# Decoder layer with convolution, state-space, cross-attention and MLP branches

A Trainium2 kernel in Tile, and a series of changes to it. Each change is traced through the code, then its result is given.

The kernel transposes 256 prompt and 64 sample tokens to feature-major form, normalises them and keeps them as high and low F32R halves, so that each projection is three matmuls per weight block. Weights stream through `raw` tiles, which `split_w` cuts into `wh` and `wl`, and the products accumulate in `pm` banks, while `px` banks carry transposes and small matmuls. The input projection feeds a state-space branch, cross-attention and a gated convolution, whose gated outputs are summed in `acc` before the MLP. Small steps are queued with `later` and emitted by `tick` inside `project`, which mixes them with the weight stream. The framework derives all semaphores from tile accesses, and a tile gets its slot at its first write, after the earlier tile there has been released.

## The inputs

The reference program's inputs, by name, type and shape:

~~~text
x_prompt: float32 [1, 256, 2048]
x_sample: float32 [8, 8, 2048]
mem_prompt: float32 [1, 256, 2048]
cache_mem_k: float32 [1, 8, 256, 4, 128]
cache_mem_v: float32 [1, 8, 256, 4, 128]
state_conv_a: float32 [1, 8, 2, 2048]
state_conv_b: float32 [1, 8, 3, 6144]
state_ssm: float32 [1, 8, 64, 64, 128]
norm_mix_pre: float32 [1, 2048]
norm_mix_post: float32 [1, 2048]
norm_mlp_pre: float32 [1, 2048]
norm_mlp_post: float32 [1, 2048]
norm_mem: float32 [1, 2048]
w_in: float32 [1, 2048, 23104]
conv_a_w: float32 [1, 3, 2048]
w_out_a: float32 [1, 2048, 2048]
conv_b_w: float32 [1, 4, 6144]
conv_b_bias: float32 [1, 6144]
dt_bias: float32 [1, 64]
a_log: float32 [1, 64]
d_skip: float32 [1, 64]
ssm_norm_w: float32 [1, 4096]
w_out_b: float32 [1, 4096, 2048]
w_mem_kv: float32 [1, 2048, 1024]
w_out_x: float32 [1, 512, 2048]
w_o: float32 [1, 2048, 2048]
w_ff1: float32 [1, 2048, 8192]
w_ff2: float32 [1, 8192, 2048]
~~~

## The kernel

This version passes the check below. Parts that the changes do not touch are left out, as marked.

~~~python
import heapq
from contextlib import ExitStack
import concourse.bass as bass
import concourse.tile as tile
from concourse import mybir
from concourse.masks import make_identity
from concourse._compat import with_exitstack
F32 = mybir.dt.float32
F32R = mybir.dt.float32r
AF = mybir.ActivationFunctionType
ALU = mybir.AluOpType
AX = mybir.AxisListType
PSUM = bass.MemoryType.PSUM
DRAM = bass.MemoryType.DRAM
P = 128
D = 2048
KD = D // P
NP = 256
NB = 8
NS = 8
TS = NB * NS
T = NP + TS
GR = 8
HG = 8
NST = 128
NM = 256
XH = 4
DFF = 8192
EPS = 1e-6
C_B, C_C, C_H = 0, 2048, 4096
C_Z = 6144
C_XBC = 10240
C_DT = 16384
C_Q = 16448
C_GA, C_GB, C_GX = 16960, 19008, 21056
@with_exitstack
def kernel_body(
    ctx: ExitStack,
    tc: tile.TileContext,
    x_prompt, x_sample, mem_prompt, cache_mem_k, cache_mem_v, state_conv_a, state_conv_b,
    state_ssm, norm_mix_pre, norm_mix_post, norm_mlp_pre, norm_mlp_post, norm_mem, w_in,
    conv_a_w, w_out_a, conv_b_w, conv_b_bias, dt_bias, a_log, d_skip, ssm_norm_w, w_out_b,
    w_mem_kv, w_out_x, w_o, w_ff1, w_ff2,
    y_prompt, y_sample, new_k, new_v, new_ca_p, new_cb_p, new_ssm_p, new_ca_s, new_cb_s, new_ssm_s,
):
    nc = tc.nc
    V, S, G, TE = nc.vector, nc.scalar, nc.gpsimd, nc.tensor
    const = ctx.enter_context(tc.tile_pool(name="const", bufs=1))
    wp = ctx.enter_context(tc.tile_pool(name="wp", bufs=3))
    pa = ctx.enter_context(tc.tile_pool(name="pa", bufs=1))
    dram = ctx.enter_context(tc.tile_pool(name="dram", bufs=1, space=DRAM))
    pm = ctx.enter_context(tc.tile_pool(name="pm", bufs=4, space=PSUM))
    px = ctx.enter_context(tc.tile_pool(name="px", bufs=4, space=PSUM))
    def mm():
        return pm.tile([P, 512], F32, name="mm")
    def ax():
        return px.tile([P, 512], F32, name="ax")
    def kview(w):
        return w.rearrange("(k p) c -> p k c", p=P)
    WIN = kview(w_in[0])
    WOA, WOB, WOX, WO = kview(w_out_a[0]), kview(w_out_b[0]), kview(w_out_x[0]), kview(w_o[0])
    WF1, WF2, WKV = kview(w_ff1[0]), kview(w_ff2[0]), kview(w_mem_kv[0])
    due, clock, order = [], [0], [0]
    def later(n, f):
        order[0] += 1
        heapq.heappush(due, (clock[0] + n, order[0], f))
    def tick():
        clock[0] += 1
        while due and due[0][0] <= clock[0]:
            heapq.heappop(due)[2]()
    def flush():
        while due:
            clock[0] = max(clock[0], due[0][0])
            heapq.heappop(due)[2]()
    def wchunk(view, k0, nk, c0, cols):
        with tc.high_priority():
            raw = wp.tile([P, nk, cols], F32, name="raw", bufs=4)
            nc.sync.dma_start(raw, view[:, k0:k0 + nk, c0:c0 + cols])
            return split_w(raw, nk, cols)
    def split_w(raw, nk, cols, pool=wp, tag="w"):
        wh = pool.tile([P, nk, cols], F32R, name=tag + "h", bufs=3)
        wl = pool.tile([P, nk, cols], F32R, name=tag + "l", bufs=3)
        S.activation(wh, raw, AF.Copy)
        V.tensor_tensor(wl, raw, wh.bitcast(F32), ALU.subtract)
        return wh, wl
    def mm3(out, wh, wl, xh, xl, first, last):
        TE.matmul(out, wh, xh, start=first, stop=False)
        TE.matmul(out, wh, xl, start=False, stop=False)
        TE.matmul(out, wl, xh, start=False, stop=last)
    def project(view, k0, kt, c0, cols, xh, xl):
        nm = cols // P
        outs = [mm() for _ in range(nm)]
        nk = min(1024 // cols, kt)
        for kb in range(0, kt, nk):
            tick()
            wh, wl = wchunk(view, k0 + kb, nk, c0, cols)
            for m in range(nm):
                for k in range(nk):
                    kk = kb + k
                    ms = slice(m * P, (m + 1) * P)
                    mm3(outs[m][:, 0:T], wh[:, k, ms], wl[:, k, ms], xh(kk), xl(kk), kk == 0, kk == kt - 1)
        return outs
    def slots(pool, ids, dt, pre="a"):
        return [pool.tile([P, 4, T], dt, name=f"{pre}{i}") for i in ids]
    def at(tiles):
        return lambda k: tiles[k // 4][:, k % 4, :]
    ident = const.tile([P, P], F32, name="ident")
    make_identity(nc, ident)
    eps = const.tile([P, 1], F32, name="eps")
    G.memset(eps, EPS)
    ones = const.tile([P, P], F32, name="ones")
    G.memset(ones, 1.0)
    def triangle(name, strict, n=P, block=0, out=None):
        m = const.tile([n, n], F32, name=name) if out is None else out
# ... lines 115 to 120 left out
        if block:
            same_block(mv, n // 8, 8)
        return m
    def same_block(mv, nb, inner):
        G.affine_select(out=mv, in_=mv, pattern=[[-8, nb], [0, inner]], compare_op=ALU.is_ge, fill=0.0, base=0, channel_multiplier=1)
        G.affine_select(out=mv, in_=mv, pattern=[[8, nb], [0, inner]], compare_op=ALU.is_ge, fill=0.0, base=7, channel_multiplier=-1)
    cmask = const.tile([P, 3, P], F32, name="cmask")
# ... lines 128 to 130 left out
    bstrict = const.tile([TS, 2, TS], F32, name="bstrict")
# ... lines 132 to 134 left out
    bones = const.tile([TS, NB], F32, name="bones")
    G.memset(bones, 1.0)
    same_block(bones.unsqueeze(2), NB, 1)
    bdup = const.tile([P, NB], F32, name="bdup")
    bd2 = const.tile([P, NB], F32, name="bd2")
# ... lines 140 to 142 left out
    for cmp_base, sign in ((-64, 1), (71, -1)):
        G.affine_select(out=bd2, in_=bd2, pattern=[[-8 * sign, NB]], compare_op=ALU.is_ge, fill=0.0, base=cmp_base, channel_multiplier=sign)
    G.tensor_tensor(bdup, bdup, bd2, ALU.add)
    G.memset(cmask[:, 1, :], 1.0)
    G.tensor_copy(cmask[:, 2, :], tri)
    vec = const.tile([P, 4, P], F32, name="vec")
    def vcol(t, i):
        return vec[:, t, i:i + 1]
    g_pre = lambda m: vcol(0, m)
    g_post = lambda m: vcol(0, 16 + m)
# ... lines 153 to 159 left out
    prevb = const.tile([P, 48, 24], F32, name="prevb")
    preva = const.tile([P, 16, 16], F32, name="preva")
    rbc = const.tile([P, T], F32, name="rbc")
    xT_d = dram.tile([P, 16, T], F32, name="xT_d")
    ac_d = dram.tile([64, T], F32, name="ac_d")
    x_p, x_s = x_prompt[0], x_sample.rearrange("b s d -> (b s) d")
    def rstd(dst, src, n):
        S.activation(dst, src, AF.Sqrt, bias=eps[0:dst.shape[0], :], scale=1.0 / n)
        V.reciprocal(dst, dst)
    xh = slots(pa, range(0, 4), F32R)
    xl = slots(pa, range(4, 8), F32R)
    XH, XL = at(xh), at(xl)
    with tc.tile_pool(name="x0", bufs=1, reuse_waits="tile") as p0:
        xt = [p0.tile([P, D], F32, name=f"xt{i}") for i in range(3)]
        toks = [(0, x_p[0:P], P), (1, x_p[P:2 * P], P), (2, x_s, TS)]
        parts = [(2, 0, D), (0, 0, D), (1, 0, D // 2), (1, D // 2, D)]
        with tc.high_priority():
            for i, c, d in parts:
                nc.sync.dma_start(xt[i][0:toks[i][2], c:d], toks[i][1][:, c:d])
        vr = p0.tile([P, 4, P], F32, name="vr")
        V.memset(vr[96:128, 2, :], 0.0)
        V.memset(vr[32:64, 3, :], 0.0)
        V.memset(vr[64:128, 3, :], 0.0)
        row = lambda a: a.rearrange("a (m p) -> (a m) p", p=P)
        q = nc.scalar
        for i, g in enumerate((norm_mix_pre, norm_mix_post, norm_mlp_pre, norm_mlp_post, norm_mem)):
            q.dma_start(vr[16 * i:16 * i + 16, 0, :], row(g))
        q.dma_start(vr[80:128, 0, :], row(conv_a_w[0]))
        q.dma_start(vr[0:96, 1, :], row(conv_b_w[0, 0:2]))
        q.dma_start(vr[96:128, 1, :], row(ssm_norm_w))
        q.dma_start(vr[0:96, 2, :], row(conv_b_w[0, 2:4]))
        q.dma_start(vr[0:48, 3, :], row(conv_b_bias))
        ss = p0.tile([P, 4], F32, name="ss")
        junk = p0.tile([P, D], F32, name="junk")
        S.activation(ss[:, 3:4], eps, AF.Sqrt)
        for j, (i, c, d) in enumerate(parts):
            n = toks[i][2]
            S.activation(junk[0:n, c:d], xt[i][0:n, c:d], AF.Square, accum_out=ss[0:n, j:j + 1])
        V.tensor_tensor(ss[:, 2:3], ss[:, 2:3], ss[:, 3:4], ALU.add)
        rps = ax()
        for j, i in ((0, 2), (1, 0), (2, 1)):
            n = toks[i][2]
            rstd(ss[0:n, j:j + 1], ss[0:n, j:j + 1], D)
            dg = p0.tile([P, P], F32, name=f"dg{i}")
            V.tensor_scalar(dg[0:n, 0:n], ident[0:n, 0:n], ss[0:n, j:j + 1], None, ALU.mult)
            TE.matmul(rps[:, i * P:i * P + n], ones[0:n, :], dg[0:n, 0:n], start=True, stop=True)
        V.tensor_copy(rbc, rps[:, 0:T])
        vps = ax()
        for i in range(4):
            TE.transpose(vps[:, i * P:(i + 1) * P], vr[:, i, :], ident)
        S.activation(vec, vps.rearrange("p (a b) -> p a b", b=P), AF.Copy)
        xT = p0.tile([P, 16, T], F32, name="xT")
        for m in range(16):
            ps = mm()
            for i, _, n in toks:
                TE.transpose(ps[:, i * P:i * P + n], xt[i][0:n, m * P:(m + 1) * P], ident[0:n, 0:n])
            S.activation(xT[:, m, :], ps[:, 0:T], AF.Copy)
        for m in range(16):
            t = p0.tile([P, T], F32, name="t", bufs=3)
            V.scalar_tensor_tensor(t, xT[:, m, :], g_pre(m), rbc, ALU.mult, ALU.mult)
            h, l = XH(m), XL(m)
            S.activation(h, t, AF.Copy)
            (G if m % 3 == 2 else V).tensor_tensor(l, t, h.bitcast(F32), ALU.subtract)
        nc.gpsimd.dma_start(xT_d, xT)
        def columns(pool, tag, kb, starts):
            raw = wp.tile([P, 4, 2 * P], F32, name="raw", bufs=4)
            for u, c in enumerate(starts):
                w = 2 * P // len(starts)
                nc.sync.dma_start(raw[:, :, u * w:(u + 1) * w], WIN[:, kb:kb + 4, c:c + w])
            return split_w(raw, 4, 2 * P, pool, tag)
        first = [mm() for _ in range(4)]
        for kb in range(0, 16, 4):
            ws = [columns(wp, "w", kb, (C_XBC + 32 * P, C_XBC + 40 * P)), columns(p0, "j", kb, (C_XBC,))]
            for k in range(4):
                kk = kb + k
                for m, ps in enumerate(first):
                    wh, wl = ws[m // 2]
                    ms = slice((m % 2) * P, (m % 2 + 1) * P)
                    mm3(ps[:, 0:T], wh[:, k, ms], wl[:, k, ms], XH(kk), XL(kk), kk == 0, kk == 15)
        sbv = state_conv_b[0].rearrange("b k c -> (b k) c")
        for f0 in (32, 0, 16):
            sb = p0.tile([48, D], F32, name="sb")
            q.dma_start(sb[0:24, :], sbv[:, f0 * P:(f0 + 16) * P])
            ps = ax()
            for f in range(16):
                TE.transpose(ps[:, f * 24:(f + 1) * 24], sb[0:24, f * P:(f + 1) * P], ident[0:24, 0:24])
            V.tensor_copy(prevb[:, f0:f0 + 16, :], ps[:, 0:384].rearrange("p (f r) -> p f r", r=24))
            if f0 == 32:
                q.dma_start(sb[32:48, :], state_conv_a[0].rearrange("b k c -> (b k) c"))
                ps = ax()
                for m in range(16):
                    TE.transpose(ps[:, m * 16:(m + 1) * 16], sb[32:48, m * P:(m + 1) * P], ident[32:48, 32:48])
                V.tensor_copy(preva, ps[:, 0:256].rearrange("p (f r) -> p f r", r=16))
    acc = slots(pa, range(8, 12), F32)
    ACC = at(acc)
    octx = ExitStack()
    op = octx.enter_context(tc.tile_pool(name="op", bufs=1, reuse_waits="tile"))
    q_d = dram.tile([P, 4, T], F32, name="q_d")
    with ExitStack() as sctx:
        sk = sctx.enter_context(tc.tile_pool(name="sk", bufs=1, reuse_waits="tile"))
        sp = sctx.enter_context(tc.tile_pool(name="ssm", bufs=1, reuse_waits="tile"))
        dtT = sk.tile([P, 3, P], F32, name="dtT")
        negA = sk.tile([P, 3, 64], F32, name="negA")
        de0 = sk.tile([P, 64], F32, name="de0")
        wst = sk.tile([P, 3, 64], F32, name="wst")
        bc = sk.tile([P, 32, 9], F32, name="bc")
        zb = sk.tile([P, 1], F32, name="zb")
        col = sk.tile([P, 1], F32, name="col")
        al = sk.tile([P, 1], F32, name="al")
        D9 = sk.tile([64, 9], F32, name="D9")
        G.memset(col, 1.0)
        for u in range(2):
            nc.scalar.dma_start(zb[64 * u:64 * u + 64, :], dt_bias.rearrange("o h -> h o"))
        nc.scalar.dma_start(al[64:128, :], a_log.rearrange("o h -> h o"))
        nc.scalar.dma_start(D9[:, 8:9], d_skip.rearrange("o h -> h o"))
        S.activation(col[64:128, :], al[64:128, :], AF.Exp)
        V.tensor_scalar(col[64:128, :], col[64:128, :], -1.0, None, ALU.mult)
        dtt = sp.tile([P, 4, T], F32, name="sz")
        dtu = sp.tile([P, 4, T], F32, name="y").rearrange("p a b -> p (a b)")
        jm = dtu[0:64, 992:1056].rearrange("p (a b) -> p a b", b=32)
        G.memset(jm, 1.0)
        G.affine_select(out=jm, in_=jm, pattern=[[-1, 2], [-2, 32]], compare_op=ALU.is_equal, fill=0.0, base=0, channel_multiplier=1)
        def dt_project():
            ps = mm()
            for kb in range(0, 16, 8):
                with tc.high_priority():
                    raw = wp.tile([P, 8, P], F32, name="raw", bufs=4)
                    for u in range(2):
                        nc.sync.dma_start(raw[:, :, 64 * u:64 * u + 64], WIN[:, kb:kb + 8, C_DT:C_DT + 64])
                    wh, wl = split_w(raw, 8, P)
                for k in range(8):
                    mm3(ps[:, 0:T], wh[:, k, :], wl[:, k, :], XH(kb + k), XL(kb + k), kb + k == 0, kb + k == 15)
            return ps
        z, e, s1, s2 = (dtt[:, i, :] for i in range(4))
        dtd, acT = dtu[:, 0:384], dtu[0:64, 384:384 + T]
        def dt_softplus(dps):
            V.tensor_scalar(z, dps[:, 0:T], zb, None, ALU.add)
            V.tensor_scalar(e, z, -1.0, None, ALU.mult)
            V.tensor_tensor(e, e, z, ALU.min)
            S.activation(e, e, AF.Exp)
            V.tensor_scalar(s1, e, 2.0, None, ALU.add)
            V.reciprocal(s1, s1)
            V.tensor_tensor(s1, s1, e, ALU.mult)
            V.tensor_tensor(s2, s1, s1, ALU.mult)
            V.tensor_scalar(e, s2, 2.0 / 17.0, 2.0 / 15.0, ALU.mult, ALU.add)
            for c in (13, 11, 9, 7, 5, 3, 1):
                V.tensor_tensor(e, e, s2, ALU.mult)
                V.tensor_scalar(e, e, 2.0 / c, None, ALU.add)
            V.tensor_tensor(e, e, s1, ALU.mult)
            V.scalar_tensor_tensor(e, z, 0.0, e, ALU.max, ALU.add)
            V.tensor_scalar(dtd[:, 0:T], e, col, None, ALU.mult)
            V.tensor_copy(dtd[:, T:384], dtd[:, NP:T])
        def dt_tokens():
            ps = ax()
            for c in range(3):
                TE.transpose(ps[:, c * P:(c + 1) * P], dtd[:, c * P:(c + 1) * P], ident)
            V.tensor_copy(dtT, ps[:, 0:384].rearrange("p (c h) -> p c h", h=P))
        def dt_sums():
            dA = [dtT[:, 0, 64:128], dtT[:, 1, 64:128], dtT[0:TS, 2, 64:128]]
            ps = ax()
# ... lines 320 to 323 left out
            V.tensor_copy(acT, ps[0:64, 0:T])
            nc.sync.dma_start(ac_d, acT)
            S.activation(D9[:, 0:8], ps[0:64, T:T + NB], AF.Exp)
            ps = ax()
            TE.matmul(ps[:, 0:64], tri, dA[0], start=True, stop=True)
# ... lines 329 to 338 left out
            S.activation(wst, ps[:, 256:448].rearrange("p (c h) -> p c h", h=64), AF.Exp)
        def dt_spread():
            ps = ax()
            for u, R in enumerate((dtu[0:64, 704:992], dtt.rearrange("p a b -> p (a b)")[0:64, 0:288])):
                V.tensor_tensor(R.rearrange("p (j c) -> p j c", c=9), jm[:, u, :].unsqueeze(2).broadcast_to([64, 32, 9]), D9.unsqueeze(1).broadcast_to([64, 32, 9]), ALU.mult)
                TE.matmul(ps[64 * u:64 * u + 64, 0:288], ones[0:64, 0:64], R, start=True, stop=True)
            V.tensor_copy(bc, ps[:, 0:288].rearrange("p (j c) -> p j c", c=9))
        dt_softplus(dt_project())
        later(3, dt_tokens)
        later(4, dt_sums)
        later(4, dt_spread)
        gs = [None] * GR
        cbs_view = new_cb_s[0].rearrange("b k c -> (b k) c")
        st_in = state_ssm[0].rearrange("b h p n -> (h p) b n")
        st_out = new_ssm_s[0].rearrange("b h p n -> (h p) b n")
        hp_out = new_ssm_p[0, 0].rearrange("h p n -> (h p) n")
        def conv(ps, f, out, nb, i):
            u = sp.tile([P, 347], F32, name="u", bufs=2)
            us = u[:, 259:347].rearrange("p (b s) -> p b s", s=11)
            G.memset(u[:, 0:3], 0.0)
            G.tensor_copy(us[:, :, 0:3], prevb[:, f, :].rearrange("p (b k) -> p b k", k=3))
            S.activation(u[:, 3:259], ps[:, 0:NP], AF.Copy)
            S.activation(us[:, :, 3:11], ps[:, NP:T].rearrange("p (b s) -> p b s", s=8), AF.Copy)
            G.tensor_copy(nb[:, i, :].rearrange("p (b k) -> p b k", k=3), u[:, 248:347].rearrange("p (b s) -> p b s", s=11)[:, :, 8:11])
            t = sp.tile([P, 344], F32, name="ct", bufs=2)
            V.tensor_scalar(t, u[:, 0:344], wb_c(0, f), b_cv(f), ALU.mult, ALU.add)
            for k in range(1, 4):
                V.scalar_tensor_tensor(t, u[:, k:k + 344], wb_c(k, f), t, ALU.mult, ALU.add)
            S.activation(out[:, 0:NP], t[:, 0:NP], AF.Silu)
            tail = t[:, 256:344].rearrange("p (b s) -> p b s", s=11)[:, :, 3:11]
            S.activation(out[:, NP:384].rearrange("p (u b s) -> p u b s", u=2, s=8), tail.unsqueeze(1).broadcast_to([P, 2, 8, 8]), AF.Silu)
        def conv_state(nb, n, c0):
            ps = ax()
            for i in range(n):
                TE.transpose(ps[0:27, i * P:(i + 1) * P], nb[:, i, :], ident)
            o = sp.tile([27, 2 * P], F32, name="nbo")
            S.activation(o[:, 0:n * P], ps[0:27, 0:n * P], AF.Copy)
            def store():
                nc.sync.dma_start(new_cb_p[0, 0][:, c0:c0 + n * P], o[0:3, 0:n * P])
                nc.sync.dma_start(cbs_view[:, c0:c0 + n * P], o[3:27, 0:n * P])
            later(1, store)
        def xbc(g):
            s = gs[g] = {}
            for name, f in (("B", 32 + g), ("C", 40 + g)):
                if g:
                    ps, = project(WIN, 0, 16, C_XBC + f * P, P, XH, XL)
                else:
                    ps = first["BC".index(name)]
                s[name] = sp.tile([P, 384], F32, name="fm" + name, bufs=1 + (name == "C"))
                nb = sp.tile([P, 2, 27], F32, name="nb", bufs=2)
# ... lines 389 to 392 left out
            for j in range(0, 4, 2):
                pss = project(WIN, 0, 16, C_XBC + (4 * g + j) * P, 2 * P, XH, XL) if g or j else first[2:4]
                nb = sp.tile([P, 2, 27], F32, name="nb", bufs=2)
                for i in range(2):
                    o = sp.tile([P, 384], F32, name="xs", bufs=6)
                    conv(pss[i], 4 * g + j + i, o, nb, i)
                    s["xs"].append(o)
                later(3, lambda nb=nb, j=j: conv_state(nb, 2, (4 * g + j) * P))
        def ssm_bc(g):
# ... lines 402 to 404 left out
            for c in range(3):
                TE.transpose(ps[:, c * P:(c + 1) * P], Bf[:, c * P:(c + 1) * P], ident)
            Bt = s["Bt"] = sp.tile([P, 2, P], F32, name="Bt")
            S.activation(Bt, ps[:, 0:256].rearrange("p (c n) -> p c n", n=P), AF.Copy)
            Bs = [sp.tile([P, P], F32R, name=f"Bs{i}") for i in range(2)]
            S.activation(Bs[0], ps[:, 256:384], AF.Copy)
            V.tensor_tensor(Bs[1], ps[:, 256:384], Bs[0].bitcast(F32), ALU.subtract)
            s["BE"] = []
            for i in range(2):
                be = sp.tile([P, NB, P], F32R, name=f"BE{i}")
                G.tensor_tensor(be, Bs[i].bitcast(F32).unsqueeze(1).broadcast_to([P, NB, P]), bdup.unsqueeze(2).broadcast_to([P, NB, P]), ALU.mult)
                s["BE"].append(be)
            ps = ax()
            TE.matmul(ps[:, 0:256], Bf[:, 0:P], Cf[:, 0:NP], start=True, stop=True)
            TE.matmul(ps[:, 256:384], Bf[:, P:2 * P], Cf[:, P:2 * P], start=True, stop=True)
            TE.matmul(ps[0:TS, 384:448], Bf[:, NP:T], Cf[:, NP:T], start=True, stop=True)
            s["cb"] = sp.tile([P, 384], F32, name="cb")
            s["cbs"] = sp.tile([TS, TS], F32, name="cbs")
            V.tensor_tensor(s["cb"], ps[:, 0:384], cmask.rearrange("p c s -> p (c s)"), ALU.mult)
            V.tensor_tensor(s["cbs"], ps[0:TS, 384:448], btri, ALU.mult)
        def perhead(a):
            return a.unsqueeze(2).broadcast_to([P, HG, 64])
        def ssm(g):
            s = gs[g]
# ... lines 429 to 431 left out
            def x_tokens():
                s["xdt"] = [sp.tile([P, HG, 64], F32, name=f"xdt{c}") for c in range(3)]
                for c in range(3):
                    ps = ax()
                    for j in range(4):
                        TE.transpose(ps[:, j * P:(j + 1) * P], xs[j][:, c * P:(c + 1) * P], ident)
                    V.tensor_tensor(s["xdt"][c], ps.rearrange("p (h e) -> p h e", e=64), perhead(dtT[:, c, hs]), ALU.mult)
                s["xdf"] = [t.rearrange("p h e -> p (h e)") for t in s["xdt"]]
                s["y"] = sp.tile([P, 4, T], F32, name="y")
            def x_weighted():
                xw = sp.tile([P, HG, 64], F32, name="xw")
                G.tensor_tensor(xw, s["xdt"][2], perhead(wst[:, 2, hs]), ALU.mult)
                xw = xw.rearrange("p h e -> p (h e)")
                XW = s["XW"] = sp.tile([P, 512], F32R, name="XW")
                S.activation(XW, xw, AF.Copy)
                V.tensor_tensor(XW[64:128, :], xw[64:128, :], XW[64:128, :].bitcast(F32), ALU.subtract)
            def pair(j):
                pj = 4 * g + j
                v = {}
                def loads():
                    v["ab"] = sp.tile([P, 2, T], F32, name="ab", bufs=3)
                    nc.sync.dma_start(v["ab"], ac_d[2 * pj:2 * pj + 2, :].unsqueeze(0).broadcast_to([P, 2, T]))
                    v["st"] = sp.tile([P, NB, NST], F32, name="st", bufs=2)
                    nc.sync.dma_start(v["st"], st_in[pj * P:(pj + 1) * P])
                def decays():
                    ab = v["ab"]
                    es = v["es"] = sp.tile([TS, 2, TS], F32, name="es", bufs=2)
                    for u in range(2):
                        h = 2 * pj + u
                        V.tensor_scalar(es[:, u, :], ab[0:TS, u, NP:T], negA[0:TS, 2, h:h + 1], 0.0, ALU.add, ALU.min)
                    S.activation(es, es, AF.Exp)
                    v["E"] = []
                    for u in range(2):
                        h = 2 * pj + u
                        E = sp.tile([P, 384], F32, name="E", bufs=3)
                        V.tensor_scalar(E[:, 0:P], ab[:, u, 0:P], negA[:, 0, h:h + 1], 0.0, ALU.add, ALU.min)
                        V.tensor_scalar(E[:, P:2 * P], ab[:, u, P:NP], de0[:, h:h + 1], 0.0, ALU.add, ALU.min)
                        V.tensor_scalar(E[:, 2 * P:3 * P], ab[:, u, P:NP], negA[:, 1, h:h + 1], 0.0, ALU.add, ALU.min)
                        S.activation(E, E, AF.Exp)
                        G.tensor_tensor(E, E, s["cb"], ALU.mult)
                        v["E"].append(E)
                    G.tensor_tensor(es, es, s["cbs"].unsqueeze(1).broadcast_to([TS, 2, TS]), ALU.mult)
                    S.activation(ab[:, :, NP:T], ab[:, :, NP:T], AF.Exp)
                def p0():
                    h0 = v["h0"] = sp.tile([P, NB, P], F32, name="h0")
                    for q4 in range(2):
                        ps = ax()
                        for b in range(4):
                            TE.transpose(ps[:, b * P:(b + 1) * P], v["st"][:, 4 * q4 + b, :], ident)
                        S.activation(h0[:, 4 * q4:4 * q4 + 4, :], ps.rearrange("p (b e) -> p b e", e=P), AF.Copy)
                def p1():
                    ps = ax()
# ... lines 484 to 486 left out
                    v["os"] = sp.tile([P, 2, P], F32, name="os")
                    S.activation(v["os"], ps[:, 0:256].rearrange("p (r e) -> p r e", e=P), AF.Copy)
                    yp = v["yp"] = ax()
                    for u in range(2):
# ... lines 491 to 494 left out
                def p2():
                    y, ab, yq = s["y"], v["ab"], ax()
                    for r in range(2):
                        TE.transpose(yq[:, r * 160:r * 160 + P], v["os"][:, r, :], ident)
                    for u in range(2):
                        hc = slice((2 * j + u) * 64, (2 * j + u + 1) * 64)
                        TE.matmul(yq[64 * u:64 * u + 64, 384:448], s["xdf"][2][0:TS, hc], v["es"][:, u, :], start=True, stop=True)
                    yo = sp.tile([P, TS], F32, name="yo", bufs=2)
                    own = yq[:, 0:320].rearrange("p (b x) -> p b x", x=40)[:, :, 0:8]
                    for u in range(2):
                        r = slice(64 * u, 64 * u + 64)
                        V.tensor_tensor(yo[r, :].rearrange("p (b t) -> p b t", t=8), own[r], ab[r, u, NP:T].rearrange("p (b t) -> p b t", t=8), ALU.mult)
                    V.tensor_tensor(yo, yo, yq[:, 384:448], ALU.add)
                    V.scalar_tensor_tensor(y[:, j, 0:NP], xs[j][:, 0:NP], bc[:, pj, 8:9], v["yp"][:, 0:NP], ALU.mult, ALU.add)
                    V.scalar_tensor_tensor(y[:, j, NP:T], xs[j][:, NP:T], bc[:, pj, 8:9], yo, ALU.mult, ALU.add)
# ... lines 510 to 527 left out
            def weigh_prompt():
                for c in range(2):
                    G.tensor_tensor(s["xdt"][c], s["xdt"][c], perhead(wst[:, c, hs]), ALU.mult)
            def prompt_state():
                ps = ax()
                for j in range(4):
                    js = slice(j * P, (j + 1) * P)
                    TE.matmul(ps[:, js], s["xdf"][0][:, js], s["Bt"][:, 0, :], start=True, stop=False)
                    TE.matmul(ps[:, js], s["xdf"][1][:, js], s["Bt"][:, 1, :], start=False, stop=True)
                hf = sp.tile([P, NB, P], F32, name="h0")[:, 0:4, :]
                S.activation(hf, ps.rearrange("p (j n) -> p j n", n=P), AF.Copy)
                later(1, lambda: nc.sync.dma_start(hp_out[512 * g:512 * g + 512].rearrange("(j p) n -> p j n", p=P), hf))
# ... lines 540 to 545 left out
        def gate(g):
            s = gs[g]
            sz = sp.tile([P, 4, T], F32, name="sz")
# ... lines 549 to 552 left out
            def product():
                y = s["y"]
                V.tensor_tensor(y, y, sz, ALU.mult)
                S.activation(sz, y, AF.Square)
                G.tensor_tensor(sz[:, 0:2, :], sz[:, 0:2, :], sz[:, 2:4, :], ALU.add)
                G.tensor_tensor(sz[:, 0, :], sz[:, 0, :], sz[:, 1, :], ALU.add)
            def norm():
# ... lines 560 to 562 left out
                rg = sp.tile([P, T], F32, name="rg")
                rstd(rg, ps[:, 0:T], 512)
                s["yh"] = op.tile([P, 4, T], F32R, name="oh")
                s["yl"] = op.tile([P, 4, T], F32R, name="ol")
# ... lines 567 to 573 left out
        def outb(g):
            s = gs[g]
            for m in range(0, 16, 2):
                pss = project(WOB, 4 * g, 4, m * P, 2 * P, lambda k: s["yh"][:, k, :], lambda k: s["yl"][:, k, :])
                for i in range(2):
                    if g == 0:
                        V.tensor_copy(ACC(m + i), pss[i][:, 0:T])
                    else:
                        V.tensor_tensor(ACC(m + i), ACC(m + i), pss[i][:, 0:T], ALU.add)
# ... lines 583 to 588 left out
        for m in range(0, 4, 2):
            pss = project(WIN, 0, 16, C_Q + m * P, 2 * P, XH, XL)
            for i in range(2):
                t = sp.tile([P, 384], F32, name="xs", bufs=6)
# ... lines 593 to 595 left out
    with ExitStack() as actx:
        sgp = actx.enter_context(tc.tile_pool(name="sgp", bufs=1, reuse_waits="tile"))
        kvp = actx.enter_context(tc.tile_pool(name="kvp", bufs=1, reuse_waits="tile"))
        kT = kvp.tile([P, 2, 512], F32, name="kT")
        vT = kvp.tile([P, 2, 512], F32, name="vT")
        def gate_b(m0, m1):
            for m in range(m0, m1, 2):
                pss = project(WIN, 0, 16, C_GB + m * P, 2 * P, XH, XL)
                for i in range(2):
                    sg = sgp.tile([P, T], F32, name="sg", bufs=3)
                    S.activation(sg, pss[i][:, 0:T], AF.Sigmoid)
                    G.tensor_tensor(ACC(m + i), ACC(m + i), sg, ALU.mult)
        with tc.tile_pool(name="mq", bufs=1, reuse_waits="tile") as mq:
            mh = mq.tile([P, 16, NM], F32R, name="mh")
            ml = mq.tile([P, 16, NM], F32R, name="ml")
            with tc.tile_pool(name="mp", bufs=1, reuse_waits="tile") as mp:
                ms = mp.tile([P, 2, 2], F32, name="ms")
                mr = mp.tile([P, 2], F32, name="mr")
                mt = [mp.tile([P, D], F32, name=f"mt{i}") for i in range(2)]
                for i in range(2):
                    nc.sync.dma_start(mt[i], mem_prompt[0, i * P:(i + 1) * P])
                    for k in range(2):
                        mj = mp.tile([P, 1024], F32, name="mj")
# ... lines 619 to 623 left out
                def mem_tiles(k0):
                    for k in range(k0, k0 + 2):
                        ps = ax()
                        for i in range(2):
                            TE.transpose(ps[:, i * P:(i + 1) * P], mt[i][:, k * P:(k + 1) * P], ident)
                        S.activation(mh[:, k, :], ps[:, 0:NM], AF.Identity, scale=g_mem(k))
                        V.scalar_tensor_tensor(ml[:, k, :], ps[:, 0:NM], g_mem(k), mh[:, k, :].bitcast(F32), ALU.mult, ALU.subtract)
# ... lines 631 to 650 left out
        with tc.tile_pool(name="att", bufs=1, reuse_waits="tile") as ap:
            qf = ap.tile([P, 4, T], F32, name="qf")
            nc.sync.dma_start(qf, q_d)
            o = ap.tile([P, 4, T], F32, name="o")
            mx = ap.tile([P, 8], F32, name="mx")
            sm = ap.tile([P, 8], F32, name="sm")
            scale = P ** -0.5
            def softmax(sc, n, mx, sm, pr):
                V.tensor_reduce(mx, sc, axis=AX.X, op=ALU.max)
                V.tensor_scalar(mx, mx, -scale, None, ALU.mult)
                for i in range(n):
                    S.activation(pr[:, i, :], sc[:, i, :], AF.Exp, bias=mx[:, i:i + 1], scale=scale, accum_out=sm[:, i:i + 1])
                V.reciprocal(sm, sm)
                for i in range(n):
                    V.tensor_scalar(pr[:, i, :], pr[:, i, :], sm[:, i:i + 1], None, ALU.mult)
            def keys(src):
                KT = ap.tile([P, 4, NM], F32, name="KT", bufs=5)
                for h2 in range(2):
                    ps = ax()
                    for h in range(2):
                        for i in range(2):
                            hh = 2 * h2 + h
                            TE.transpose(ps[:, h * NM + i * P:h * NM + (i + 1) * P], src[:, i, hh * P:(hh + 1) * P], ident)
                    S.activation(KT[:, 2 * h2:2 * h2 + 2, :], ps.rearrange("p (h m) -> p h m", m=NM), AF.Copy)
                return KT
            w = {}
            def prompt_keys():
                w["KT"] = keys(kT)
            def prompt_scores(h2):
                w["pr"] = [ap.tile([P, 2, NM], F32, name=f"pr{i}") for i in range(2)]
                for i in range(2):
                    ps = ax()
                    for h in range(2):
                        hh = 2 * h2 + h
                        TE.matmul(ps[:, h * NM:(h + 1) * NM], qf[:, hh, i * P:(i + 1) * P], w["KT"][:, hh, :], start=True, stop=True)
                    c = slice(4 * h2 + 2 * i, 4 * h2 + 2 * i + 2)
                    softmax(ps.rearrange("p (h m) -> p h m", m=NM), 2, mx[:, c], sm[:, c], w["pr"][i])
            def prompt_probs(h2):
                w["PT"] = []
                for h in range(2):
# ... lines 691 to 694 left out
                    PT = ap.tile([P, 2, NM], F32, name="PT", bufs=2)
                    V.tensor_copy(PT, ps.rearrange("p (m q) -> p m q", q=NM))
                    w["PT"].append(PT)
            def prompt_out(h2):
                for h in range(2):
                    hh = 2 * h2 + h
                    ps = ax()
                    for mtile in range(2):
                        TE.matmul(ps[:, 0:NM], vT[:, mtile, hh * P:(hh + 1) * P], w["PT"][h][:, mtile, :], start=mtile == 0, stop=mtile == 1)
                    V.tensor_copy(o[:, hh, 0:NP], ps[:, 0:NM])
# ... lines 705 to 709 left out
            qm = ap.tile([P, 4, NB, 32], F32, name="qm")
# ... lines 711 to 714 left out
            def sample_load(b):
                w["kc", b] = ap.tile([P, 2, 512], F32, name="kc", bufs=5)
                nc.sync.dma_start(w["kc", b], cache_mem_k[0, b].rearrange("(i p) h d -> p i (h d)", p=P))
            def sample_keys(b):
                w["KT", b] = keys(w["kc", b])
            def sample_scores(r):
                ps = ax()
                for i in range(4):
                    for h in range(4):
                        TE.matmul(ps[32 * h:32 * h + 32, 0:NM], qm[:, h, 4 * r + i, :], w["KT", 4 * r + i][:, h, :], start=i == 0, stop=i == 3)
                w["pr", r] = ap.tile([P, 1, NM], F32, name="prs", bufs=2)
                softmax(ps[:, 0:NM].unsqueeze(1), 1, mx[:, r:r + 1], sm[:, r:r + 1], w["pr", r])
            def sample_probs(r):
                ps = ax()
                for i in range(2):
                    TE.transpose(ps[:, i * P:(i + 1) * P], w["pr", r][:, 0, i * P:(i + 1) * P], ident)
                w["PS", r] = ap.tile([P, 2, P], F32, name="PS", bufs=2)
                V.tensor_copy(w["PS", r], ps[:, 0:NM].rearrange("p (i c) -> p i c", c=P))
            def sample_vload(b):
                w["vc", b] = ap.tile([P, 2, 512], F32, name="kc", bufs=5)
                nc.sync.dma_start(w["vc", b], cache_mem_v[0, b].rearrange("(i p) h d -> p i (h d)", p=P))
            def sample_out(r):
                ps = ax()
                for k in range(4):
                    for i in range(2):
                        for h in range(4):
                            TE.matmul(ps[32 * h:32 * h + 32, k * P:(k + 1) * P], w["PS", r][:, i, 32 * h:32 * h + 32], w["vc", 4 * r + k][:, i, h * P:(h + 1) * P], start=i == 0, stop=i == 1)
                w["os", r] = ap.tile([P, 4, P], F32, name="osb")
                V.tensor_copy(w["os", r], ps.rearrange("p (k d) -> p k d", d=P))
            def sample_place(r):
                ps = ax()
                for k in range(4):
                    TE.transpose(ps[:, k * P:(k + 1) * P], w["os", r][:, k, :], ident)
                for k in range(4):
                    c = NP + 32 * r + 8 * k
                    V.tensor_copy(o[:, :, c:c + 8], ps[:, k * P:(k + 1) * P].rearrange("p (h t) -> p h t", t=32)[:, :, 8 * k:8 * k + 8])
# ... lines 751 to 759 left out
            def halves():
                w["oh"] = op.tile([P, 4, T], F32R, name="oh")
                w["ol"] = op.tile([P, 4, T], F32R, name="ol")
                S.activation(w["oh"], o, AF.Copy)
                V.tensor_tensor(w["ol"], o, w["oh"].bitcast(F32), ALU.subtract)
# ... lines 765 to 768 left out
    def gated(pool, c0, view, kt, rh, rl, done=None):
        for m in range(0, 16, 2):
            pg = project(WIN, 0, 16, c0 + m * P, 2 * P, XH, XL)
            sg = []
            for i in range(2):
                t = pool.tile([P, T], F32, name="tp", bufs=4)
# ... lines 775 to 782 left out
    with tc.tile_pool(name="lx", bufs=1, reuse_waits="tile") as lx:
        gated(lx, C_GX, WOX, 4, lambda k: oh[:, k, :], lambda k: ol[:, k, :])
    octx.close()
    with ExitStack():
        with ExitStack():
            pb = ctx.enter_context(tc.tile_pool(name="pb", bufs=1, reuse_waits="tile"))
            vh, vl = slots(pb, range(0, 4), F32R, "b"), slots(pb, range(4, 8), F32R, "b")
            VH, VL = at(vh), at(vl)
            cas_view = new_ca_s[0].rearrange("b k c -> (b k) c")
            with tc.tile_pool(name="ca", bufs=1, reuse_waits="tile") as cp:
                for m in range(0, 16, 2):
                    pc = project(WIN, 0, 16, C_C + m * P, 2 * P, XH, XL)
                    cS = []
                    for i in range(2):
                        c = cp.tile([P, T], F32, name="cS", bufs=2)
# ... lines 798 to 801 left out
                    nb = cp.tile([P, 2, 18], F32, name="na", bufs=2)
                    for i in range(2):
                        f = m + i
                        u = cp.tile([P, 338], F32, name="ua", bufs=2)
# ... lines 806 to 812 left out
                        t = cp.tile([P, 336], F32, name="ta", bufs=2)
# ... lines 814 to 820 left out
                    no = cp.tile([18, 2 * P], F32, name="nao", bufs=2)
# ... lines 822 to 825 left out
                    for i in range(2):
                        f = m + i
                        vv = cp.tile([P, T], F32, name="vv", bufs=2)
# ... lines 829 to 833 left out
            pb2 = ctx.enter_context(tc.tile_pool(name="pb2", bufs=1, reuse_waits="tile"))
            lt = ctx.enter_context(tc.tile_pool(name="lt", bufs=1, reuse_waits="tile"))
            def tmp(name):
                return lt.tile([P, T], F32, name=name, bufs=4)
            xh2, xl2 = slots(pb2, range(8, 12), F32R, "b"), slots(pb2, range(12, 16), F32R, "b")
            MH, ML = at(xh2), at(xl2)
            def halve(f):
                S.activation(MH(f), ACC(f), AF.Copy)
                V.tensor_tensor(ML(f), ACC(f), MH(f).bitcast(F32), ALU.subtract)
            gated(lt, C_GA, WOA, 16, VH, VL, halve)
            if True:
# ... lines 845 to 849 left out
                sq = [lt.tile([P, 384], F32, name=f"sq{i}") for i in range(2)]
                G.memset(sq[0][:, T:384], 0.0)
                def squares(acc_t, src, f):
# ... lines 853 to 855 left out
                    t = lt.tile([P, 384], F32, name="tq", bufs=2) if f >= 14 else tmp("tp")
# ... lines 857 to 862 left out
                def rms_bcast(tiles, n):
                    ps = ax()
                    for i, t in enumerate(tiles):
                        TE.matmul(ps[:, 0:T], ones, t[:, 0:T], start=i == 0, stop=i == len(tiles) - 1)
                    rstd(rbc, ps[:, 0:T], n)
# ... lines 868 to 876 left out
                HH, HL = at(hh), at(hl)
# ... lines 878 to 888 left out
                def flat(t):
                    return t.rearrange("p a b -> p (a b)")
                def tokens_of(dst, key, src):
                    i, n4 = key
                    n = rows[i]
                    ps = ax()
                    for j in range(4):
                        TE.transpose(ps[0:n, j * P:(j + 1) * P], src[n4][:, j, i * P:i * P + n], ident)
                    d = dst[key][0:n, :]
                    S.activation(d, ps[0:n, :], AF.Copy)
                def place(dst, pool, pre, first, keys):
                    for j in range(0, len(keys), 2):
                        t = flat(pool.tile([P, 4, T], F32, name=f"{pre}{first + j // 2}"))
                        for u, key in enumerate(keys[j:j + 2]):
                            dst[key] = t[:, 512 * u:512 * u + 512]
                def place_residual(late):
                    if late:
                        place(x1t, pa, "a", 4, pieces[8:])
                    else:
                        place(x1t, pa, "a", 0, pieces[:8])
# ... lines 909 to 912 left out
                def late_residual():
                    ps = {}
                    for key in pieces[8:]:
                        ps[key] = ax()
                        for j in range(4):
                            TE.transpose(ps[key][0:TS, j * P:(j + 1) * P], x1[key[1]][:, j, 2 * P:T], ident)
                    place_residual(True)
                    for key in pieces[8:]:
                        S.activation(x1t[key][0:TS, :], ps[key][0:TS, :], AF.Copy)
                later(50, late_residual)
                ff = slots(pa, range(8, 12), F32)
                FF = at(ff)
                for blk in range(4):
                    rh, rl = slots(pb2, range(8, 12), F32R, "b"), slots(pb2, range(12, 16), F32R, "b")
                    RH, RL = at(rh), at(rl)
# ... lines 928 to 957 left out
                r = lt.tile([P, 3], F32, name="r")
# ... lines 959 to 976 left out
_INS = ['x_prompt', 'x_sample', 'mem_prompt', 'cache_mem_k', 'cache_mem_v', 'state_conv_a', 'state_conv_b',
# ... lines 978 to 980 left out
_OUTS = [(1, 256, 2048), (8, 8, 2048), (1, 1, 256, 4, 128), (1, 1, 256, 4, 128), (1, 1, 2, 2048), (1, 1, 3, 6144),
         (1, 1, 64, 64, 128), (1, 8, 2, 2048), (1, 8, 3, 6144), (1, 8, 64, 64, 128)]
def kernel(**inputs):
# ... lines 984 to 990 left out
    for name in _INS:
        a = _np.ascontiguousarray(inputs[name])
        arrays[f"in_{name}_dram"] = a
        args.append(nc.dram_tensor(f"in_{name}_dram", a.shape, _mybir.dt.from_np(a.dtype), kind="ExternalInput").ap())
    for i, shape in enumerate(_OUTS):
        args.append(nc.dram_tensor(f"out_{i}_dram", shape, F32, kind="ExternalOutput").ap())
# ... lines 997 to 1001 left out
~~~

## The check

Each version is built for the chip and then run in the instruction-level simulator with its race detector on. The run must end, and the outputs must be finite and agree with the reference within bounds. A version can fail by a data race (a PSUM bank conflict among them), a semaphore race, a deadlock, NaN or inf, wrong values, a read of memory that it has not written, or a refusal by the build. The simulator fills memory that was never written with NaN and refuses most reads of bytes that still belong to an earlier tile. Tile gives a tile its slot at its first write; tiles of one tag take their slots in the order in which the code first writes them, while other ready work may be reordered; a deadlock over slots is found when the kernel is built.

## Change 1, to the kernel above

~~~diff
--- before.py
+++ after.py
@@ -181,7 +181,7 @@
         V.memset(vr[32:64, 3, :], 0.0)
         V.memset(vr[64:128, 3, :], 0.0)
         row = lambda a: a.rearrange("a (m p) -> (a m) p", p=P)
-        q = nc.scalar
+        q = nc.sync
         for i, g in enumerate((norm_mix_pre, norm_mix_post, norm_mlp_pre, norm_mlp_post, norm_mem)):
             q.dma_start(vr[16 * i:16 * i + 16, 0, :], row(g))
         q.dma_start(vr[80:128, 0, :], row(conv_a_w[0]))
~~~

The change issues the loads of `vr` and `sb` on the Sync queue instead of the Scalar queue. Two things are to be checked: whether no `sb` load that `prevb` and `preva` need sits on that queue behind a `raw` load that itself waits for `conv` to release `first`, and whether every row of `vr` is written, by memset or load, before the transposes into `vps` read it.

The eight `raw` tiles of the `first` loop are emptied by `split_w`, and their halves by matmuls into `first`, so no `conv` takes part there. `dt_project` needs a fifth `mm` tile beside the four of `first`; its matmuls wait for a `conv` read, and a later `raw` load can wait on those matmuls. Such a load gets its slot only once that read has been ordered, and where the read depends on `prevb`, the `sb` load was ordered before it. The `sb` loads themselves wait for the single `sb` slot, which transposes free through `ax` tiles that `V.tensor_copy` empties. No circle runs through the Sync queue.

`vr` has four blocks of 128 rows. Block 0 is loaded as 5 × 16 rows plus rows 80 to 127, block 1 as 96 plus 32. Block 2 has 96 loaded and 32 memset. Block 3 has memsets on 32 to 63 and 64 to 127 and a load on 0 to 47, ordered after the memset it overlaps. Each transpose waits for these writers' semaphores, whichever queue issued the loads.

Verdict: it passes the check.

Result: the version passed the check.

## Change 2, to the kernel above

~~~diff
--- before.py
+++ after.py
@@ -189,6 +189,28 @@
         q.dma_start(vr[96:128, 1, :], row(ssm_norm_w))
         q.dma_start(vr[0:96, 2, :], row(conv_b_w[0, 2:4]))
         q.dma_start(vr[0:48, 3, :], row(conv_b_bias))
+        sbv = state_conv_b[0].rearrange("b k c -> (b k) c")
+        runs = []
+        for f0, nf, i in ((32, 10, 8), (0, 10, 9), (10, 10, 10), (20, 10, 11)):
+            t = pa.tile([P, 4, T], F32, name=f"a{i}").rearrange("p a b -> p (a b)")
+            q.dma_start(t[0:24, 0:nf * P], sbv[:, f0 * P:(f0 + nf) * P])
+            runs.append((f0, nf, t))
+        sb = p0.tile([48, D], F32, name="sb")
+        q.dma_start(sb[0:24, 0:2 * P], sbv[:, 30 * P:32 * P])
+        q.dma_start(sb[0:24, 2 * P:8 * P], sbv[:, 42 * P:48 * P])
+        runs += [(30, 2, sb), (42, 6, sb[:, 2 * P:8 * P])]
+        q.dma_start(sb[32:48, :], state_conv_a[0].rearrange("b k c -> (b k) c"))
+        def previous(lo, hi):
+            for f0, nf, t in runs[lo:hi]:
+                ps = ax()
+                for f in range(nf):
+                    TE.transpose(ps[:, f * 24:(f + 1) * 24], t[0:24, f * P:(f + 1) * P], ident[0:24, 0:24])
+                V.tensor_copy(prevb[:, f0:f0 + nf, :], ps[:, 0:24 * nf].rearrange("p (f r) -> p f r", r=24))
+        def previous_a():
+            ps = ax()
+            for m in range(16):
+                TE.transpose(ps[:, m * 16:(m + 1) * 16], sb[32:48, m * P:(m + 1) * P], ident[32:48, 32:48])
+            V.tensor_copy(preva, ps[:, 0:256].rearrange("p (f r) -> p f r", r=16))
         ss = p0.tile([P, 4], F32, name="ss")
         junk = p0.tile([P, D], F32, name="junk")
         S.activation(ss[:, 3:4], eps, AF.Sqrt)
@@ -229,6 +251,11 @@
             return split_w(raw, 4, 2 * P, pool, tag)
         first = [mm() for _ in range(4)]
         for kb in range(0, 16, 4):
+            if kb == 8:
+                previous(0, 2)
+            if kb == 12:
+                previous(2, 6)
+                previous_a()
             ws = [columns(wp, "w", kb, (C_XBC + 32 * P, C_XBC + 40 * P)), columns(p0, "j", kb, (C_XBC,))]
             for k in range(4):
                 kk = kb + k
@@ -236,20 +263,6 @@
                     wh, wl = ws[m // 2]
                     ms = slice((m % 2) * P, (m % 2 + 1) * P)
                     mm3(ps[:, 0:T], wh[:, k, ms], wl[:, k, ms], XH(kk), XL(kk), kk == 0, kk == 15)
-        sbv = state_conv_b[0].rearrange("b k c -> (b k) c")
-        for f0 in (32, 0, 16):
-            sb = p0.tile([48, D], F32, name="sb")
-            q.dma_start(sb[0:24, :], sbv[:, f0 * P:(f0 + 16) * P])
-            ps = ax()
-            for f in range(16):
-                TE.transpose(ps[:, f * 24:(f + 1) * 24], sb[0:24, f * P:(f + 1) * P], ident[0:24, 0:24])
-            V.tensor_copy(prevb[:, f0:f0 + 16, :], ps[:, 0:384].rearrange("p (f r) -> p f r", r=24))
-            if f0 == 32:
-                q.dma_start(sb[32:48, :], state_conv_a[0].rearrange("b k c -> (b k) c"))
-                ps = ax()
-                for m in range(16):
-                    TE.transpose(ps[:, m * 16:(m + 1) * 16], sb[32:48, m * P:(m + 1) * P], ident[32:48, 32:48])
-                V.tensor_copy(preva, ps[:, 0:256].rearrange("p (f r) -> p f r", r=16))
     acc = slots(pa, range(8, 12), F32)
     ACC = at(acc)
     octx = ExitStack()
~~~

The change loads the convolution state early, into tiles tagged `a8` to `a11` and one `sb`, and transposes it inside the `first` loop. Two things are to be checked: whether the six entries of `runs` fill all 48 blocks of `prevb` from the columns that were loaded, and whether `acc` takes the slots `a8` to `a11` only after the transposes have read them.

The entries of `runs` name blocks 32 to 41, 0 to 9, 10 to 19, 20 to 29, 30 to 31 and 42 to 47, which is 10 + 10 + 10 + 10 + 2 + 6 = 48, each once. A tile of tag `a8` has 4 × 320 = 1280 columns, exactly the `nf * P` loaded into it. `sb` holds two blocks in columns 0 to 255 and six in 256 to 1023, and the last entry passes `sb[:, 2 * P:8 * P]`, so `f` from 0 to 5 meets loaded columns. `previous(0, 2)` and `previous(2, 6)` together visit all six entries.

`pa` keeps one slot per tag. The early tile `a8` is written by one load on rows 0 to 23 and read by ten transposes, and its release depends on all of them. `acc` is written in `outb`, further down, so that write waits for the release. The transposes need only the loads, `ident` and an `ax` slot; their seven `ax` tiles are each emptied by a `V.tensor_copy`. Nothing they need comes from `acc`, so the slots pass on in order.

Verdict: it passes the check.

Result: the version passed the check.

## Change 3, on top of change 2

~~~diff
--- before.py
+++ after.py
@@ -251,11 +251,6 @@
             return split_w(raw, 4, 2 * P, pool, tag)
         first = [mm() for _ in range(4)]
         for kb in range(0, 16, 4):
-            if kb == 8:
-                previous(0, 2)
-            if kb == 12:
-                previous(2, 6)
-                previous_a()
             ws = [columns(wp, "w", kb, (C_XBC + 32 * P, C_XBC + 40 * P)), columns(p0, "j", kb, (C_XBC,))]
             for k in range(4):
                 kk = kb + k
@@ -263,6 +258,20 @@
                     wh, wl = ws[m // 2]
                     ms = slice((m % 2) * P, (m % 2 + 1) * P)
                     mm3(ps[:, 0:T], wh[:, k, ms], wl[:, k, ms], XH(kk), XL(kk), kk == 0, kk == 15)
+        sbv = state_conv_b[0].rearrange("b k c -> (b k) c")
+        for f0 in (32, 0, 16):
+            sb = p0.tile([48, D], F32, name="sb")
+            q.dma_start(sb[0:24, :], sbv[:, f0 * P:(f0 + 16) * P])
+            ps = ax()
+            for f in range(16):
+                TE.transpose(ps[:, f * 24:(f + 1) * 24], sb[0:24, f * P:(f + 1) * P], ident[0:24, 0:24])
+            V.tensor_copy(prevb[:, f0:f0 + 16, :], ps[:, 0:384].rearrange("p (f r) -> p f r", r=24))
+            if f0 == 32:
+                q.dma_start(sb[32:48, :], state_conv_a[0].rearrange("b k c -> (b k) c"))
+                ps = ax()
+                for m in range(16):
+                    TE.transpose(ps[:, m * 16:(m + 1) * 16], sb[32:48, m * P:(m + 1) * P], ident[32:48, 32:48])
+                V.tensor_copy(preva, ps[:, 0:256].rearrange("p (f r) -> p f r", r=16))
     acc = slots(pa, range(8, 12), F32)
     ACC = at(acc)
     octx = ExitStack()
~~~

The change drops the calls of `previous` and `previous_a` and restores the later `sb` loop, while the early loads stay. Two things are to be checked: whether the early `sb` and the tiles `a8` to `a11`, now without readers, give their slots to the later `sb` and to `acc` once their loads land, and whether the restored loop fills `prevb` and `preva` before `conv` and the later code read them.

The early `sb` has three accessors, the two loads of rows 0 to 23 and the load of rows 32 to 47; `a8` to `a11` have one load each. A tile's release depends on all its accessors, and a load counts as finished at its full semaphore count. The loop's first `sb` load therefore waits for three completions, and the write of each `acc` tile in `outb` for one. That wait matters, since the Trainium skill's "DMA: Bandwidth & Descriptors" says completion is not FIFO per issuing engine. The early loads go into slots that are free, so they land and every slot passes on.

The restored loop takes `f0` as 32, 0 and 16 with 16 blocks each, which covers blocks 0 to 47. It rebinds `sb`, so its transposes read the freshly loaded tile. Each trip fills 16 × 24 = 384 columns of an `ax` tile and copies them to `prevb`; the first trip also fills the 16 × 16 = 256 columns of `preva`. The `prevb` read in `conv` stands below the loop and depends on those copies.

Verdict: it passes the check.

Result: the version passed the check.

## Change 4, on top of change 3

~~~diff
--- before.py
+++ after.py
@@ -160,6 +160,9 @@
     prevb = const.tile([P, 48, 24], F32, name="prevb")
     preva = const.tile([P, 16, 16], F32, name="preva")
     rbc = const.tile([P, T], F32, name="rbc")
+    zb = const.tile([P, 1], F32, name="zb")
+    al = const.tile([P, 1], F32, name="al")
+    D9 = const.tile([64, 9], F32, name="D9")
     xT_d = dram.tile([P, 16, T], F32, name="xT_d")
     ac_d = dram.tile([64, T], F32, name="ac_d")
     x_p, x_s = x_prompt[0], x_sample.rearrange("b s d -> (b s) d")
@@ -189,6 +192,15 @@
         q.dma_start(vr[96:128, 1, :], row(ssm_norm_w))
         q.dma_start(vr[0:96, 2, :], row(conv_b_w[0, 2:4]))
         q.dma_start(vr[0:48, 3, :], row(conv_b_bias))
+        def columns(kb, starts):
+            raw = wp.tile([P, 4, 2 * P], F32, name="raw", bufs=4)
+            for u, c in enumerate(starts):
+                w = 2 * P // len(starts)
+                q.dma_start(raw[:, :, u * w:(u + 1) * w], WIN[:, kb:kb + 4, c:c + w])
+            return raw
+        def pair_of(kb):
+            return columns(kb, (C_XBC + 32 * P, C_XBC + 40 * P)), columns(kb, (C_XBC,))
+        raws = {kb: pair_of(kb) for kb in (0, 4)}
         sbv = state_conv_b[0].rearrange("b k c -> (b k) c")
         runs = []
         for f0, nf, i in ((32, 10, 8), (0, 10, 9), (10, 10, 10), (20, 10, 11)):
@@ -200,6 +212,10 @@
         q.dma_start(sb[0:24, 2 * P:8 * P], sbv[:, 42 * P:48 * P])
         runs += [(30, 2, sb), (42, 6, sb[:, 2 * P:8 * P])]
         q.dma_start(sb[32:48, :], state_conv_a[0].rearrange("b k c -> (b k) c"))
+        for u in range(2):
+            q.dma_start(zb[64 * u:64 * u + 64, :], dt_bias.rearrange("o h -> h o"))
+        q.dma_start(al[64:128, :], a_log.rearrange("o h -> h o"))
+        q.dma_start(D9[:, 8:9], d_skip.rearrange("o h -> h o"))
         def previous(lo, hi):
             for f0, nf, t in runs[lo:hi]:
                 ps = ax()
@@ -213,19 +229,36 @@
             V.tensor_copy(preva, ps[:, 0:256].rearrange("p (f r) -> p f r", r=16))
         ss = p0.tile([P, 4], F32, name="ss")
         junk = p0.tile([P, D], F32, name="junk")
+        xT = p0.tile([P, 16, T], F32, name="xT")
         S.activation(ss[:, 3:4], eps, AF.Sqrt)
-        for j, (i, c, d) in enumerate(parts):
+        def square(j):
+            i, c, d = parts[j]
             n = toks[i][2]
             S.activation(junk[0:n, c:d], xt[i][0:n, c:d], AF.Square, accum_out=ss[0:n, j:j + 1])
-        V.tensor_tensor(ss[:, 2:3], ss[:, 2:3], ss[:, 3:4], ALU.add)
         rps = ax()
-        for j, i in ((0, 2), (1, 0), (2, 1)):
+        def reciprocal_rms(j, i):
             n = toks[i][2]
             rstd(ss[0:n, j:j + 1], ss[0:n, j:j + 1], D)
             dg = p0.tile([P, P], F32, name=f"dg{i}")
             V.tensor_scalar(dg[0:n, 0:n], ident[0:n, 0:n], ss[0:n, j:j + 1], None, ALU.mult)
             TE.matmul(rps[:, i * P:i * P + n], ones[0:n, :], dg[0:n, 0:n], start=True, stop=True)
-        V.tensor_copy(rbc, rps[:, 0:T])
+        def features(i, copy):
+            n = toks[i][2]
+            per = 512 // n
+            for m in range(0, 16, per):
+                ps = mm()
+                for u in range(per):
+                    TE.transpose(ps[:, u * n:(u + 1) * n], xt[i][0:n, (m + u) * P:(m + u + 1) * P], ident[0:n, 0:n])
+                copy(xT[:, m:m + per, i * P:i * P + n], ps.rearrange("p (u c) -> p u c", c=n))
+        square(0)
+        features(2, V.tensor_copy)
+        reciprocal_rms(0, 2)
+        square(1)
+        features(0, V.tensor_copy)
+        reciprocal_rms(1, 0)
+        square(2)
+        square(3)
+        V.tensor_tensor(ss[:, 2:3], ss[:, 2:3], ss[:, 3:4], ALU.add)
         vps = ax()
         for i in range(4):
             TE.transpose(vps[:, i * P:(i + 1) * P], vr[:, i, :], ident)
@@ -285,15 +318,8 @@
         de0 = sk.tile([P, 64], F32, name="de0")
         wst = sk.tile([P, 3, 64], F32, name="wst")
         bc = sk.tile([P, 32, 9], F32, name="bc")
-        zb = sk.tile([P, 1], F32, name="zb")
         col = sk.tile([P, 1], F32, name="col")
-        al = sk.tile([P, 1], F32, name="al")
-        D9 = sk.tile([64, 9], F32, name="D9")
         G.memset(col, 1.0)
-        for u in range(2):
-            nc.scalar.dma_start(zb[64 * u:64 * u + 64, :], dt_bias.rearrange("o h -> h o"))
-        nc.scalar.dma_start(al[64:128, :], a_log.rearrange("o h -> h o"))
-        nc.scalar.dma_start(D9[:, 8:9], d_skip.rearrange("o h -> h o"))
         S.activation(col[64:128, :], al[64:128, :], AF.Exp)
         V.tensor_scalar(col[64:128, :], col[64:128, :], -1.0, None, ALU.mult)
         dtt = sp.tile([P, 4, T], F32, name="sz")
@@ -302,7 +328,7 @@
         G.memset(jm, 1.0)
         G.affine_select(out=jm, in_=jm, pattern=[[-1, 2], [-2, 32]], compare_op=ALU.is_equal, fill=0.0, base=0, channel_multiplier=1)
         def dt_project():
-            ps = mm()
+            ps = ax()
             for kb in range(0, 16, 8):
                 with tc.high_priority():
                     raw = wp.tile([P, 8, P], F32, name="raw", bufs=4)
@@ -366,9 +392,9 @@
                 TE.matmul(ps[64 * u:64 * u + 64, 0:288], ones[0:64, 0:64], R, start=True, stop=True)
             V.tensor_copy(bc, ps[:, 0:288].rearrange("p (j c) -> p j c", c=9))
         dt_softplus(dt_project())
-        later(3, dt_tokens)
-        later(4, dt_sums)
-        later(4, dt_spread)
+        later(4, dt_tokens)
+        later(5, dt_sums)
+        later(5, dt_spread)
         gs = [None] * GR
         cbs_view = new_cb_s[0].rearrange("b k c -> (b k) c")
         st_in = state_ssm[0].rearrange("b h p n -> (h p) b n")
~~~

The change moves the small loads earlier, preloads `raws`, splits the norm and transpose work into per-block functions, and gives `dt_project` an `ax()` accumulator with later follow-ups. Two things are to be checked: whether `rbc` holds the reciprocal RMS of all three token blocks when `scalar_tensor_tensor` reads it, and whether the preloaded `raw` tiles and the first `xT` hand their slots to the later tiles of those tags.

`rbc` is allocated in `const`, and every line from there to `V.scalar_tensor_tensor(t, xT[:, m, :], g_pre(m), rbc, ALU.mult, ALU.mult)` is printed. In the version it starts from, one line on that stretch writes it, `V.tensor_copy(rbc, rps[:, 0:T])`; the diff deletes that line and adds no other writer. `rstd(rbc, ps[:, 0:T], n)` in `rms_bcast` stands far below and is ordered after this read. At `m` = 0 VectorE reads 320 columns of `rbc` that nothing has written.

A second fault lies beneath: `reciprocal_rms` is called with (0, 2) and (1, 0) only, so `rps[:, 128:256]` is never filled. With the copy gone, no instruction reads `rps`, and this fault is not met.

The slots do pass on. Four preloaded `raw` tiles fill the four slots and are released when their loads land. The first `xT` is released after the copies of `features`, and the second is filled for all 16 blocks. The normalisation then stops on the unwritten `rbc`.

Verdict: it reads memory that it has not written, or goes out of bounds.

Result: the version read memory that it had not written, or went out of bounds.

~~~text
RuntimeError: Attempt to read data for sbuf tensor rbc_118 (id: 20) accessed memory that's uninitialized
~~~
